# A change to a kernel

A Trainium2 kernel in Tile. Each change is traced through the code before it is run; then its result is given, and at the end why.

## The inputs

From the reference program:

~~~python
D_MODEL = 1024
BATCH = 1
SEQ = 512
DEPTH = 2
HG_HEADS = 4
HG_DK = 128
HG_DV = 128
HG_WIDTH = HG_HEADS * HG_DK
HG_CHUNK = 64
AT_HEADS = 8
AT_KV_HEADS = 2
AT_HEAD_DIM = 64
AT_WIDTH = AT_HEADS * AT_HEAD_DIM
AT_KV_WIDTH = AT_KV_HEADS * AT_HEAD_DIM
WINDOW = 128
ATT_BLOCK = 128
N_BRANCH = 2
D_FF = 2816
N_NORMS = 6
EPS = 1e-6
IN_SIZES = (HG_WIDTH, HG_WIDTH, HG_WIDTH, HG_WIDTH,
            AT_WIDTH, AT_KV_WIDTH, AT_KV_WIDTH, D_MODEL, D_MODEL)
D_IN = sum(IN_SIZES)
IN_SPLITS = tuple(int(v) for v in np.cumsum(IN_SIZES)[:-1])
D_BRANCH = 512
D_MIX = 3 * D_BRANCH
A_HEADS = 4
A_QK_DIM = 64
A_V_DIM = 2 * A_QK_DIM
A_QK_COLS = A_HEADS * 2 * A_QK_DIM
A_V_COLS = A_HEADS * A_V_DIM
B_HEADS = 4
B_QK_DIM = 64
B_V_DIM = 128
B_QK_COLS = B_HEADS * B_QK_DIM
B_V_COLS = B_HEADS * B_V_DIM
RET_CHUNK = 128
ROPE_BASE = 10000.0
C_GROUPS = 4
C_GROUP_DIM = D_BRANCH // C_GROUPS
POOL_WINDOWS = (2, 4, 8, 16)
NUM_BUCKETS = 32
MAX_DISTANCE = 128
Q_BLOCK = 128
def setup_inputs(seed=0):
    out = dict(first_inputs(seed))
    for name, value in second_inputs(seed + 1).items():
        if name != "x":
            out[name + "_2"] = value
    return out
def setup_inputs(seed=0):
    import zlib
    import numpy as np
    out = dict(_drawn_inputs(seed))
    spreads = {}
    factors = {'attn_sinks': 2.673, 'diff_subln_w_2': 5.914, 'pool_scale_2': 2.741, 'rel_bias_2': 5.241}
    for name, (base, spread) in spreads.items():
        noise = np.random.default_rng([zlib.crc32(name.encode()), seed]).standard_normal(out[name].shape)
        drawn = base * np.exp(spread * noise) if base else spread * noise
        out[name] = __import__('jax').numpy.asarray(drawn.astype(out[name].dtype))
    for name, factor in factors.items():
        out[name] = (out[name] * factor).astype(out[name].dtype)
    return out
~~~

## The kernel

This version passes the check below. Parts that the changes do not touch are left out, as marked.

~~~python
import math
from contextlib import ExitStack
import numpy as np
import concourse.bass as bass
import concourse.bacc as bacc
import concourse.tile as tile
from concourse import mybir
from concourse.bass_utils import run_bass_kernel_spmd
from concourse.masks import make_identity
F32 = mybir.dt.float32
F32R = mybir.dt.float32r
AF = mybir.ActivationFunctionType
ALU = mybir.AluOpType
AX = mybir.AxisListType
PSUM = bass.MemoryType.PSUM
DRAM = bass.MemoryType.DRAM
P = 128
T = 512
NT = T // P
KT = 8
EPS = 1e-6
NEG = 1e30
class K:
    pass
def setup(tc, ctx, a):
# ... lines 26 to 28 left out
    k.cp = ctx.enter_context(tc.tile_pool(name="cp", bufs=1))
    k.xp = ctx.enter_context(tc.tile_pool(name="xp", bufs=8))
    k.wp = ctx.enter_context(tc.tile_pool(name="wp", bufs=3))
    k.rp = ctx.enter_context(tc.tile_pool(name="rp", bufs=2))
    k.psA = ctx.enter_context(tc.tile_pool(name="psA", bufs=4, space=PSUM))
    k.psB = ctx.enter_context(tc.tile_pool(name="psB", bufs=4, space=PSUM))
    k.ident = k.cp.tile([P, P], F32, name="ident")
    make_identity(nc, k.ident)
    k.ones = k.cp.tile([P, P], F32, name="ones")
    nc.gpsimd.memset(k.ones, 1.0)
    k.onesr = k.cp.tile([P, P], F32R, name="onesr")
    nc.scalar.copy(k.onesr, k.ones)
    k.eps = k.cp.tile([P, 1], F32, name="eps")
    nc.gpsimd.memset(k.eps, EPS)
    return k
def load_gains(k):
    nc, a = k.nc, k.a
    rows = k.cp.tile([P, P], F32, name="grows")
# ... lines 47 to 60 left out
    pt = psm(k)
    nc.tensor.transpose(pt[:, :n], rows[:n], k.ident[:n, :n])
    k.gT = k.cp.tile([P, P], F32, name="gT")
    nc.vector.tensor_copy(k.gT[:, :n], pt[:, :n])
    k.gTh = k.cp.tile([P, P], F32, name="gTh")
    nc.vector.tensor_scalar(k.gTh[:, :n], k.gT[:, :n], 0.5, None, op0=ALU.mult)
def gains(k, name, idx, n, half=False):
    c = k.gcol[name] + idx * n
    return (k.gTh if half else k.gT)[:, c : c + n]
def psa(k):
    return k.psA.tile([P, T], F32, name="mm", tag="mm")
def psm(k):
    return k.psB.tile([P, T], F32, name="sm", tag="sm")
def mm3(nc, ps, lh, ll, rh, rl, start, stop):
    nc.tensor.matmul(ps, lh, rh, start=start, stop=False)
    nc.tensor.matmul(ps, lh, rl, start=False, stop=False)
    nc.tensor.matmul(ps, ll, rh, start=False, stop=stop)
def load(k, src, n, w=256):
    raw = k.wp.tile([P, 2048], F32, name="raw", tag="raw")
    v = raw[:, : n * w].rearrange("p (k c) -> p k c", k=n)
    k.nc.sync.dma_start(v, src.rearrange("(k p) c -> p k c", p=P))
    return v
def split(k, s):
    n, w = s.shape[1], s.shape[2]
    wh = k.wp.tile([P, 1024], F32R, name="wh", tag="wh")
    wl = k.wp.tile([P, 1024], F32R, name="wl", tag="wl")
    wh = wh[:, : n * w].rearrange("p (k c) -> p k c", k=n)
    wl = wl[:, : n * w].rearrange("p (k c) -> p k c", k=n)
    k.nc.scalar.copy(wh, s)
    k.nc.vector.tensor_tensor(wl, s, wh.bitcast(F32), op=ALU.subtract)
    return wh, wl
def proj(k, ps, w, x):
    wh, wl = w
    xh, xl = x
    n = len(xh)
    for i in range(n):
        mm3(k.nc, ps, wh[:, i], wl[:, i], xh[i], xl[i], i == 0, i == n - 1)
def tiles_of(k, wsrc, x):
    n = len(x[0])
    cols = wsrc.shape[1]
    w = 2048 // n
    for c0 in range(0, cols, w):
        cw = min(w, cols - c0)
        raw = load(k, wsrc[:, c0 : c0 + cw], n, cw)
        for m in range(cw // P):
            ws = split(k, raw[:, :, m * P : (m + 1) * P])
            ps = psa(k)
            proj(k, ps, ws, x)
            yield ps
def token_tiles(k, wsrc, x):
# ... lines 111 to 114 left out
    ps = [psa(k) for _ in range(NT)]
# ... lines 116 to 127 left out
def newacc(k):
    return k.rp.tile([P, T], F32, name="acc", tag="acc")
def accum(k, acc, src, first):
    nc = k.nc
    if first:
        nc.scalar.activation(acc, src, AF.Square)
        return
    sq = k.rp.tile([P, T], F32, name="sq", tag="sq")
    nc.scalar.activation(sq, src, AF.Square)
    nc.gpsimd.tensor_tensor(acc, acc, sq, op=ALU.add)
def stats(k, acc):
    nc = k.nc
    ps = psm(k)
    for j in range(NT):
        nc.tensor.matmul(ps[:, j : j + 1], acc[:, j * P : (j + 1) * P], k.ones[:, 0:1], start=True, stop=True)
    st = k.rp.tile([P, 2, NT], F32, name="st", tag="st")
    rs = k.rp.tile([P, NT], F32, name="rs", tag="rs")
    nc.scalar.activation(rs, ps[:, :NT], AF.Sqrt, scale=1.0 / (KT * P), bias=k.eps[:, 0:1])
    nc.vector.tensor_scalar(st[:, 0], ps[:, :NT], 1.0 / (KT * P), EPS, op0=ALU.mult, op1=ALU.add)
    nc.vector.reciprocal(rs, rs)
    nc.vector.tensor_tensor(st[:, 1], rs, rs, op=ALU.mult)
    nc.vector.scalar_tensor_tensor(st[:, 1], st[:, 1], -0.5, st[:, 0], op0=ALU.mult, op1=ALU.mult)
    nc.vector.scalar_tensor_tensor(rs, st[:, 1], 1.5, rs, op0=ALU.add, op1=ALU.mult)
    dg = k.rp.tile([P, NT, P], F32, name="dg", tag="dg", bufs=1)
    nc.vector.tensor_tensor(dg, k.ident.unsqueeze(1).to_broadcast([P, NT, P]),
                            rs.unsqueeze(2).to_broadcast([P, NT, P]), op=ALU.mult)
    pb = psm(k)
    nc.tensor.matmul(pb, k.ones, dg.rearrange("p a b -> p (a b)"), start=True, stop=True)
    r = k.rp.tile([P, T], F32, name="r", tag="r")
    nc.scalar.copy(r, pb)
    return rs, r
def xhl(k):
    return (k.xp.tile([P, T], F32R, name="xh", tag="xh"), k.xp.tile([P, T], F32R, name="xl", tag="xl"))
def hilo(k, h, l, src, scale=None):
    nc = k.nc
    if scale is None:
        nc.scalar.copy(h, src)
        nc.vector.tensor_tensor(l, src, h.bitcast(F32), op=ALU.subtract)
    else:
        nc.scalar.activation(h, src, AF.Copy, scale=scale)
        nc.vector.scalar_tensor_tensor(l, src, scale, h.bitcast(F32), op0=ALU.mult, op1=ALU.subtract)
def xupdate(k, x32, y, gc, r, gn):
    nc = k.nc
    hs, ls, acc = [], [], newacc(k)
# ... lines 172 to 182 left out
def load_x(k, x):
    nc = k.nc
    x32 = [k.xp.tile([P, T], F32, name="x32", tag="x32") for _ in range(KT)]
    with k.tc.tile_pool(name="xin", bufs=4) as xi:
        xs = []
        for j in range(NT):
            t = xi.tile([P, KT * P], F32, name="xin")
            nc.sync.dma_start(t, x[j * P : (j + 1) * P])
            xs.append(t)
        for i in range(KT):
            pt = psm(k)
# ... lines 194 to 197 left out
def ffn(k, ap, wg, wu, wd, x, r):
# ... lines 199 to 201 left out
    for ti, (m0, n) in enumerate([(0, 8), (8, 8), (16, 6)]):
        ah, al = [], []
        for mp in range(m0, m0 + n, 2):
            rg = load(k, wg[:, mp * P : mp * P + 256], KT)
            ru = load(k, wu[:, mp * P : mp * P + 256], KT)
            for m in range(2):
# ... lines 208 to 212 left out
                g1 = ap.tile([P, T], F32, name="g1", tag="g1", bufs=2)
                nc.vector.tensor_tensor(g1, psg, r, op=ALU.mult)
                nc.scalar.activation(g1, g1, AF.Silu)
                u1 = ap.tile([P, T], F32, name="u1", tag="u1", bufs=2)
                nc.vector.tensor_tensor(u1, psu, r, op=ALU.mult)
                nc.gpsimd.tensor_tensor(u1, u1, g1, op=ALU.mult)
                h = ap.tile([P, T], F32R, name="ah", tag="ah", bufs=8)
                l = ap.tile([P, T], F32R, name="al", tag="al", bufs=8)
# ... lines 221 to 223 left out
        for mp in range(0, KT, 2):
            rd = load(k, wd[m0 * P : (m0 + n) * P, mp * P : mp * P + 256], n)
            for m in range(2):
# ... lines 227 to 229 left out
                if ti == 0:
                    y[i] = ap.tile([P, T], F32, name="y", tag="y", bufs=KT)
# ... lines 232 to 237 left out
def ffn_block(k, x32, x, acc, l, wg, wu, wd, post, gn):
    with k.tc.tile_pool(name="ap", bufs=2) as ap:
        rs, r = stats(k, acc)
        y, yacc = ffn(k, ap, k.a[wg][l], k.a[wu][l], k.a[wd][l], x, r)
        _, r = stats(k, yacc)
        return xupdate(k, x32, y, gains(k, "norm_gains", l * 6 + post, KT, half=True), r, gn)
def gate2(k, tmp, ps, r):
    nc = k.nc
    t = tmp("gt")
    nc.vector.scalar_tensor_tensor(t, ps, 0.5, r, op0=ALU.mult, op1=ALU.mult)
    th = tmp("gth")
    nc.scalar.activation(th, t, AF.Tanh)
    return t, th
def head_norm(k, tmp, o):
    nc = k.nc
    sq = k.rp.tile([P, T], F32, name="sq", tag="sq")
    nc.scalar.activation(sq, o, AF.Square)
    h, l = tmp("hnh", F32R), tmp("hnl", F32R)
    hilo(k, h, l, sq)
    ps = psm(k)
    nc.tensor.matmul(ps, k.onesr, h, start=True, stop=False)
    nc.tensor.matmul(ps, k.onesr, l, start=False, stop=True)
    nc.scalar.activation(sq, ps, AF.Ln, scale=1.0 / P, bias=k.eps[:, 0:1])
    nc.scalar.activation(sq, sq, AF.Exp, scale=-0.5)
    return sq
def silu_gate(k, tmp, ps, r):
    t, th = gate2(k, tmp, ps, r)
    k.nc.vector.scalar_tensor_tensor(t, th, 1.0, t, op0=ALU.add, op1=ALU.mult)
    return t
def gated_norm(k, tmp, po, gcol, ps, r, oh, ol):
    nc = k.nc
    t = silu_gate(k, tmp, ps, r)
    n = head_norm(k, tmp, po)
    nc.gpsimd.tensor_tensor(po, po, n, op=ALU.mult)
    if gcol is None:
        nc.gpsimd.tensor_tensor(po, po, t, op=ALU.mult)
    else:
        nc.vector.scalar_tensor_tensor(po, po, gcol, t, op0=ALU.mult, op1=ALU.mult)
    hilo(k, oh, ol, po)
def maker(pool, bufs):
    return lambda name, dt=F32: pool.tile([P, T], dt, name=name, tag="tmp" + ("r" if dt is F32R else ""), bufs=bufs)
# ... lines 279 to 293 left out
def softplus_tail(k, t, src, bias=0.0):
    nc = k.nc
    if isinstance(bias, float):
        nc.scalar.activation(t, src, AF.Abs)
    else:
        nc.scalar.activation(t, src, AF.Identity, bias=bias)
        nc.scalar.activation(t, t, AF.Abs)
    nc.scalar.activation(t, t, AF.Exp, scale=-1.0)
    nc.scalar.activation(t, t, AF.Ln, bias=k.ones[:, 0:1])
    return t
def hgrn(k, x, rs, r, l, ox):
    nc, a, tc = k.nc, k.a, k.tc
    w = a["w_in"][l]
    with ExitStack() as st:
        p = st.enter_context(tc.tile_pool(name="hg", bufs=2))
        tmp = maker(p, 4)
        m = p.tile([P, 9 * P], F32R, name="cm", bufs=1)
        mk = p.tile([P, 8 * P], F32, name="cmk", bufs=1)
# ... lines 312 to 316 left out
        if l > 0:
            lb = p.tile([P, 6, 4], F32, name="lb", bufs=1)
            c1, L, n1, lnlb, lnoml = (lb[:, i] for i in (0, 1, 2, 3, 4))
            src = a["hgrn_lower_bounds"].rearrange("l (h p) -> (l h) p", p=P)
            hb = p.tile([8, P], F32, name="hb", bufs=1)
            nc.gpsimd.dma_start(hb, src)
            pt = psm(k)
            nc.tensor.transpose(pt[:, :8], hb, k.ident[:8, :8])
            nc.vector.tensor_copy(n1, pt[:, :4])
            nc.vector.tensor_tensor(c1, n1, pt[:, 4:8], op=ALU.subtract)
# ... lines 327 to 333 left out
        for j, ps in enumerate(token_tiles(k, w[:, 1024:1536], x)):
            t = p.tile([P, T], F32, name="v", bufs=NT)
# ... lines 336 to 339 left out
        for h in range(4):
            hs = slice(h * P, (h + 1) * P)
            z = tmp("z")
            nc.vector.tensor_tensor(z, next(fgen), r, op=ALU.mult)
            L = softplus_tail(k, tmp("L"), z)
            kT = p.tile([P, T], F32, name="kT")
# ... lines 346 to 351 left out
            if l > 0:
                L = softplus_tail(k, tmp("L"), z, c1[:, h : h + 1])
                nc.vector.tensor_scalar(z, z, c1[:, h : h + 1], 0.0, op0=ALU.add, op1=ALU.max)
                nc.vector.scalar_tensor_tensor(z, z, lnlb[:, h : h + 1], L, op0=ALU.add, op1=ALU.add)
            pt = psm(k)
            for c in range(NT):
                nc.tensor.transpose(pt[:, c * P : (c + 1) * P], z[:, c * P : (c + 1) * P], k.ident)
            gh = p.tile([P, T], F32R, name="gh")
            gl = p.tile([P, T], F32R, name="gl")
            hilo(k, gh, gl, pt)
            pt = psm(k)
            for c in range(NT - 1):
# ... lines 364 to 367 left out
            nc.scalar.activation(kdT[:, : 3 * P], pt[:, : 3 * P], AF.Exp)
            nc.vector.tensor_tensor(kdT[:, : 3 * P], kdT[:, : 3 * P], kT[:, : 3 * P], op=ALU.mult)
            pt = psm(k)
            for c in range(NT - 1):
                nc.tensor.transpose(pt[:, c * P : (c + 1) * P], kdT[:, c * P : (c + 1) * P], k.ident)
            kd = p.tile([P, 3 * P], F32, name="kd")
            nc.scalar.copy(kd, pt[:, : 3 * P])
            t, th = gate2(k, tmp, next(qgen), r)
            q = p.tile([P, T], F32, name="q")
            nc.vector.scalar_tensor_tensor(q, th, 1.0, t, op0=ALU.add, op1=ALU.mult)
            o = ox[h]
            state = None
            for c in range(NT):
                cs = slice(c * P, (c + 1) * P)
                e = p.tile([P, 8, P], F32, name="e", bufs=2)
                for b in range(2):
                    ps = psm(k)
                    nc.tensor.matmul(ps, gh[:, cs], m[:, b * T : (b + 1) * T], start=True, stop=False)
                    nc.tensor.matmul(ps, gl[:, cs], m[:, b * T : (b + 1) * T], start=False, stop=True)
                    nc.scalar.activation(e[:, b * 4 : b * 4 + 4].rearrange("p a b -> p (a b)"), ps, AF.Exp)
                kc, qc = kT[:, cs], q[:, cs]
                xl_ = p.tile([P, 7, P], F32, name="xl_")
                nc.vector.tensor_tensor(xl_, e[:, 0:7], kc.unsqueeze(1).to_broadcast([P, 7, P]), op=ALU.mult)
                if 0 < c < NT - 1:
                    gend = p.tile([P, 1], F32, name="gend")
                    nc.gpsimd.tensor_copy(gend, e[:, 7, P - 1 : P])
                nc.vector.tensor_tensor(e, e, qc.unsqueeze(1).to_broadcast([P, 8, P]), op=ALU.mult)
                sm = p.tile([P, 8, P], F32, name="sm_")
                for b in range(2):
                    ps = psm(k)
                    for i in range(4):
                        n = b * 4 + i
                        d = ps[:, i * P : (i + 1) * P]
                        if n < 7:
                            nc.tensor.matmul(d, xl_[:, n], e[:, n], start=True, stop=True)
                        else:
                            nc.tensor.matmul(d, kc, qc, start=True, stop=True)
                    nc.vector.tensor_tensor(sm[:, b * 4 : b * 4 + 4].rearrange("p a b -> p (a b)"), ps,
                                            mk[:, b * T : (b + 1) * T], op=ALU.mult)
                nc.gpsimd.tensor_tensor(sm[:, 0:4], sm[:, 0:4], sm[:, 4:8], op=ALU.add)
                nc.gpsimd.tensor_tensor(sm[:, 0:2], sm[:, 0:2], sm[:, 2:4], op=ALU.add)
                nc.gpsimd.tensor_tensor(sm[:, 0], sm[:, 0], sm[:, 1], op=ALU.add)
                ps = psm(k)
                nc.tensor.matmul(ps[:, :P], v[c][:, hs], sm[:, 0], start=True, stop=(c == 0))
                if c > 0:
                    nc.tensor.matmul(ps[:, :P], state, e[:, 7], start=False, stop=True)
                nc.scalar.copy(o[:, cs], ps[:, :P])
                if c < NT - 1:
                    ps = psm(k)
                    nc.tensor.matmul(ps[:, :P], kd[:, cs], v[c][:, hs], start=True, stop=True)
                    ns = p.tile([P, P], F32, name="ns", bufs=3)
                    if c == 0:
                        nc.scalar.copy(ns, ps[:, :P])
                    else:
                        nc.vector.scalar_tensor_tensor(ns, state, gend, ps[:, :P], op0=ALU.mult, op1=ALU.add)
                    state = ns
def attn_consts():
    d = (np.arange(P)[:, None] + P - np.arange(2 * P)[None, :]).astype(np.float32)
    return {"c_dm": np.where((d >= 0) & (d < P), d, np.float32(NEG))}
def window_attention(k, x, rs, r, l, oh, ol):
    nc, a, tc = k.nc, k.a, k.tc
    w = a["w_in"][l]
    H = 64
    with ExitStack() as st:
        p = st.enter_context(tc.tile_pool(name="at", bufs=2))
        dm = p.tile([P, 2 * P], F32, name="dm", bufs=1)
        nc.gpsimd.dma_start(dm, a["c_dm"])
        sink = p.tile([P, 8], F32, name="sink", bufs=1)
        src = a["attn_sinks"]
        nc.gpsimd.dma_start(sink, bass.AP(src.tensor, src.offset + l * 8, [[0, P], [1, 8]]))
        vh = p.tile([P, NT, P], F32R, name="vh", bufs=1)
        vl = p.tile([P, NT, P], F32R, name="vl", bufs=1)
        for j, ps in enumerate(token_tiles(k, w[:, 2688:2816], x)):
            hilo(k, vh[:, j], vl[:, j], ps, rs[:, j : j + 1])
        kh, kl = [], []
        for ps in tiles_of(k, w[:, 2560:2688], x):
            t = p.tile([P, T], F32, name="tq", bufs=1)
            nc.vector.tensor_tensor(t, ps, r, op=ALU.mult)
            for b in (0, 1):
                s = slice(b * H, b * H + H)
                o = slice(H - b * H, 2 * H - b * H)
                h_ = p.tile([P, T], F32R, name="kh", bufs=2)
                l_ = p.tile([P, T], F32R, name="kl", bufs=2)
# ... lines 451 to 457 left out
        for g in range(2):
            qs = []
            for i in range(2):
                t = p.tile([P, T], F32, name="tq", bufs=1)
                nc.vector.scalar_tensor_tensor(t, next(qgen), 0.125, r, op0=ALU.mult, op1=ALU.mult)
                for b in (0, 1):
                    s = slice(b * H, b * H + H)
                    o = slice(H - b * H, 2 * H - b * H)
                    qt = p.tile([P, T], F32R, name="qs", bufs=4)
# ... lines 467 to 469 left out
            for j in range(NT):
                k0 = 0 if j > 0 else P
                nk = 2 * P - k0
                s = p.tile([P, 4, 2 * P], F32, name="s")
                sv = s[:, :, k0:]
                for hp in range(2):
                    ps = psm(k)
# ... lines 477 to 485 left out
                sc = p.tile([P, 3, 4], F32, name="sc")
# ... lines 487 to 496 left out
                nc.vector.reciprocal(den, den)
                nc.vector.tensor_tensor(sv, sv, den.unsqueeze(2).to_broadcast([P, 4, nk]), op=ALU.mult)
                po = psm(k)
                blocks = [0, 1] if j > 0 else [1]
                for b in blocks:
                    pt = psm(k)
                    for i in range(4):
                        nc.tensor.transpose(pt[:, i * P : (i + 1) * P], s[:, i, b * P : (b + 1) * P], k.ident)
                    th = p.tile([P, T], F32R, name="pth")
                    tl = p.tile([P, T], F32R, name="ptl")
# ... lines 507 to 516 left out
def branch_gate(k, tmp, wb, o, wg, x, r, m, first):
    nc = k.nc
    for i, (pg, py) in enumerate(zip(tiles_of(k, wg, x), tiles_of(k, wb, o))):
        t, th = gate2(k, tmp, pg, r)
        if first:
            nc.vector.scalar_tensor_tensor(m[i], th, 1.0, py, op0=ALU.add, op1=ALU.mult)
        else:
            nc.vector.scalar_tensor_tensor(t, th, 1.0, py, op0=ALU.add, op1=ALU.mult)
            nc.vector.tensor_tensor(m[i], m[i], t, op=ALU.add)
def mixer1(k, x32, x, acc, l, gn):
# ... lines 527 to 529 left out
    with ExitStack() as st:
        p = st.enter_context(tc.tile_pool(name="m1", bufs=1, side="right"))
        parts = lambda t: [t[:, i] for i in range(4)]
        with tc.tile_pool(name="m1x", bufs=4) as px:
            ox = [px.tile([P, T], F32, name="ox") for _ in range(4)]
            hgrn(k, x, rs, r, l, ox)
            hh = p.tile([P, 4, T], F32R, name="hh")
            hl = p.tile([P, 4, T], F32R, name="hl")
            hg = gains(k, "hgrn_head_gain", l, 1)
            with tc.tile_pool(name="m1g", bufs=1) as pg:
# ... lines 540 to 542 left out
        pm = st.enter_context(tc.tile_pool(name="m1m", bufs=KT))
        m = [pm.tile([P, T], F32, name="m") for _ in range(KT)]
        with tc.tile_pool(name="m1a", bufs=1) as pa:
            tmp = maker(pa, 3)
            oh = pa.tile([P, 4, T], F32R, name="oh")
            ol = pa.tile([P, 4, T], F32R, name="ol")
# ... lines 549 to 559 left out
        for i, ps in enumerate(tiles_of(k, a["w_out"][l], (mh, ml))):
# ... lines 561 to 563 left out
        _, r = stats(k, yacc)
        return xupdate(k, x32, y, gains(k, "norm_gains", l * 6 + 3, KT), r, gn)
NB, HALF, MAXE, MAXD = 32, 16, 8, 128
SW = 896
POOLW = (2, 4, 8, 16)
# ... lines 569 to 591 left out
def bias_strips(k, dram):
    nc, a, tc = k.nc, k.a, k.tc
    with tc.tile_pool(name="bs", bufs=1) as p:
        oneh = p.tile([NB, 1024], F32, name="oneh")
        nc.gpsimd.dma_start(oneh, a["c_onehot"])
        rb = p.tile([NB, 4], F32, name="rb")
        nc.gpsimd.dma_start(rb, a["rel_bias_2"])
        flip = p.tile([P, P], F32, name="flip")
        nc.gpsimd.dma_start(flip, a["c_flip"])
        vec = p.tile([4, 1024], F32, name="vec")
        for b in range(2):
            ps = psm(k)
            nc.tensor.matmul(ps[:4], rb, oneh[:, b * T : (b + 1) * T], start=True, stop=True)
            nc.scalar.copy(vec[:, b * T : (b + 1) * T], ps[:4])
        vd = dram.tile([4, 1024], F32, name="vd")
        nc.gpsimd.dma_start(vd, vec)
        out = dram.tile([4, P, SW], F32, name="strips")
        for h in range(4):
            hk = p.tile([P, SW], F32, name="hk", bufs=2)
            nc.gpsimd.dma_start(hk, bass.AP(vd.tensor, vd.offset + h * 1024, [[1, P], [1, SW]]))
            t = p.tile([P, SW], F32, name="strip", bufs=2)
            for b in range(2):
                ps = psm(k)
                nc.tensor.matmul(ps[:, : SW // 2], flip, hk[:, b * 448 : b * 448 + 448], start=True, stop=True)
                nc.scalar.copy(t[:, b * 448 : b * 448 + 448], ps[:, :448])
            nc.gpsimd.dma_start(out[h], t)
    return out
def branch_out(k, pool, wo, o, x32):
    nc = k.nc
    for i, ps in enumerate(tiles_of(k, wo, o)):
        nc.vector.tensor_tensor(x32[i], x32[i], ps, op=ALU.add)
def diff_attention(k, x, rs, r, l, strips, x32):
    nc, a, tc = k.nc, k.a, k.tc
    w = a["w_in_2"][l]
    H = 64
    lam_init = 0.8 - 0.6 * math.exp(-0.3 * l)
    with ExitStack() as st:
        p = st.enter_context(tc.tile_pool(name="da", bufs=2))
        tmp = maker(p, 2)
        dl = p.tile([P, 4, H], F32, name="dl", bufs=1)
        src = a["diff_lambda_2"]
        nc.gpsimd.dma_start(dl, bass.AP(src.tensor, src.offset + l * 4 * H, [[0, P], [H, 4], [1, H]]))
        lam = p.tile([P, 4], F32, name="lam", bufs=1)
# ... lines 635 to 639 left out
        gcol = p.tile([P, 1], F32, name="gcol", bufs=1)
        nc.vector.tensor_scalar(gcol, gains(k, "diff_subln_w_2", l, 1), 1.0 - lam_init, None, op0=ALU.mult)
        vh = p.tile([P, NT, T], F32R, name="vh", bufs=1)
        vl = p.tile([P, NT, T], F32R, name="vl", bufs=1)
        for j, ps in enumerate(token_tiles(k, w[:, 1024:1536], x)):
# ... lines 645 to 647 left out
        for h, (pq, pk) in enumerate(zip(tiles_of(k, w[:, 0:512], x), tiles_of(k, w[:, 512:1024], x))):
            qs, kh, kl = [], [], []
            strip = p.tile([P, SW], F32, name="strip")
            nc.gpsimd.dma_start(strip, strips[h])
            t = p.tile([P, T], F32, name="tq", bufs=1)
            nc.vector.scalar_tensor_tensor(t, pq, 0.125, r, op0=ALU.mult, op1=ALU.mult)
            for b in (0, 1):
                s = slice(b * H, b * H + H)
                o = slice(H - b * H, 2 * H - b * H)
                qt = p.tile([P, T], F32R, name="qs", bufs=3)
# ... lines 658 to 660 left out
            t = p.tile([P, T], F32, name="tq", bufs=1)
            nc.vector.tensor_tensor(t, pk, r, op=ALU.mult)
            for b in (0, 1):
                s = slice(b * H, b * H + H)
                o = slice(H - b * H, 2 * H - b * H)
                h_ = p.tile([P, T], F32R, name="kh", bufs=3)
                l_ = p.tile([P, T], F32R, name="kl", bufs=3)
# ... lines 668 to 673 left out
            th = p.tile([P, NT, T], F32R, name="th", bufs=1)
            tl = p.tile([P, NT, T], F32R, name="tl", bufs=1)
            for j in range(NT):
                sc = p.tile([P, 4], F32, name="sc", bufs=4)
                es = []
                for b in range(2):
                    ps = psm(k)
                    nc.tensor.matmul(ps, qs[b][:, j * P : (j + 1) * P], kh[b], start=True, stop=False)
                    nc.tensor.matmul(ps, qs[b][:, j * P : (j + 1) * P], kl[b], start=False, stop=True)
                    e = p.tile([P, T], F32, name="e%d" % b, bufs=2 - b)
# ... lines 684 to 691 left out
                nc.vector.tensor_scalar(es[1], es[1], sc[:, 3:4], None, op0=ALU.mult)
                nc.vector.scalar_tensor_tensor(es[0], es[0], sc[:, 2:3], es[1], op0=ALU.mult, op1=ALU.subtract)
                pt = psm(k)
                for i in range(NT):
# ... lines 696 to 698 left out
            po = psm(k)
# ... lines 700 to 702 left out
            o = p.tile([P, T], F32, name="o")
            nc.scalar.copy(o, po)
            pg = next(gate)
            oh = p.tile([P, T], F32R, name="oh", bufs=4)
            ol = p.tile([P, T], F32R, name="ol", bufs=4)
# ... lines 708 to 711 left out
def retention(k, x, rs, r, l, x32):
    nc, a, tc = k.nc, k.a, k.tc
    w = a["w_in_2"][l]
    H = 64
    with ExitStack() as st:
        p = st.enter_context(tc.tile_pool(name="re", bufs=2))
        tmp = maker(p, 2)
        cos = p.tile([P, T], F32, name="cos", bufs=1)
        sin = p.tile([P, T], F32, name="sin", bufs=1)
        swap = p.tile([P, P], F32, name="swap", bufs=1)
        rel = p.tile([P, SW], F32, name="rel", bufs=1)
# ... lines 723 to 726 left out
        lg = p.tile([P, 8], F32, name="lg", bufs=1)
        src = a["ret_decay_logit_2"]
        nc.gpsimd.dma_start(lg, bass.AP(src.tensor, src.offset + l * 8, [[0, P], [1, 8]]))
        tail = softplus_tail(k, p.tile([P, 8], F32, name="lgt", bufs=1), lg)
        nc.vector.scalar_tensor_tensor(lg, lg, 0.0, tail, op0=ALU.min, op1=ALU.subtract)
        nc.vector.tensor_scalar(lg[:, 4:8], lg[:, 4:8], -1.0, None, op0=ALU.mult)
        vh = p.tile([P, NT, T], F32R, name="vh", bufs=1)
        vl = p.tile([P, NT, T], F32R, name="vl", bufs=1)
        for j, ps in enumerate(token_tiles(k, w[:, 2560:3072], x)):
# ... lines 736 to 740 left out
        for hp in range(2):
            rot = []
            for gen, sc in ((tq, 1.0), (tk, 0.125)):
                t = p.tile([P, T], F32, name="t")
                nc.vector.scalar_tensor_tensor(t, next(gen), sc, r, op0=ALU.mult, op1=ALU.mult)
                ps = psm(k)
                nc.tensor.matmul(ps, swap, t, start=True, stop=True)
                t2 = p.tile([P, T], F32, name="t2")
# ... lines 749 to 752 left out
            for b in (0, 1):
# ... lines 754 to 756 left out
                ks = p.tile([P, T], F32R, name="ks")
                qh = p.tile([P, T], F32R, name="qh")
                ql = p.tile([P, T], F32R, name="ql")
# ... lines 760 to 765 left out
                d = p.tile([P, SW], F32, name="d")
                d2 = p.tile([P, SW], F32, name="d2", bufs=1)
# ... lines 768 to 771 left out
                po = psm(k)
                for i in range(NT):
                    ps = psm(k)
# ... lines 775 to 777 left out
                    t = p.tile([P, T], F32, name="wt")
                    nc.vector.tensor_tensor(t, ps, d[:, c0 : c0 + T], op=ALU.mult)
                    th = p.tile([P, T], F32R, name="wth")
                    tl = p.tile([P, T], F32R, name="wtl")
# ... lines 782 to 784 left out
                t = p.tile([P, T], F32, name="o")
                nc.scalar.copy(t, po)
                oh = p.tile([P, T], F32R, name="oh", bufs=4)
                ol = p.tile([P, T], F32R, name="ol", bufs=4)
# ... lines 789 to 792 left out
def pooling(k, x, r, l, x32):
    nc, a, tc = k.nc, k.a, k.tc
    w = a["w_in_2"][l]
    PAD = 16
    with ExitStack() as st:
        p = st.enter_context(tc.tile_pool(name="po", bufs=2))
        tmp = maker(p, 2)
        cnt = p.tile([P, 4, T], F32, name="cnt", bufs=1)
        src = a["c_cnt"]
        nc.gpsimd.dma_start(cnt, bass.AP(src.tensor, src.offset, [[0, P], [T, 4], [1, T]]))
        pw = p.tile([P, 4, P], F32, name="pw", bufs=1)
# ... lines 804 to 807 left out
        for g, (pu, pg) in enumerate(zip(tiles_of(k, w[:, 3584:4096], x), tiles_of(k, w[:, 4096:4608], x))):
            v = POOLW[g]
            u = p.tile([P, T + 2 * PAD], F32, name="u")
# ... lines 811 to 814 left out
            while n < v:
                nx = p.tile([P, T + 2 * PAD], F32, name="pa")
# ... lines 817 to 820 left out
            t = p.tile([P, T], F32, name="pt")
            nc.gpsimd.tensor_tensor(t, cur[:, s0 : s0 + T], cnt[:, g], op=ALU.mult)
            nc.gpsimd.tensor_tensor(t, t, u[:, PAD : PAD + T], op=ALU.subtract)
            h_ = p.tile([P, T], F32R, name="ph")
            l_ = p.tile([P, T], F32R, name="pl")
            hilo(k, h_, l_, t)
            ps = psm(k)
            mm3(nc, ps, pwh[:, g], pwl[:, g], h_, l_, True, True)
            gt = silu_gate(k, tmp, pg, r)
            o = p.tile([P, T], F32, name="o")
            nc.vector.scalar_tensor_tensor(o, ps, pscale[:, g : g + 1], gt, op0=ALU.mult, op1=ALU.mult)
            oh = p.tile([P, T], F32R, name="oh", bufs=4)
            ol = p.tile([P, T], F32R, name="ol", bufs=4)
# ... lines 834 to 837 left out
def mixer2(k, x32, x, acc, l, gn, strips):
    rs, r = stats(k, acc)
    diff_attention(k, x, rs, r, l, strips, x32)
    retention(k, x, rs, r, l, x32)
    pooling(k, x, r, l, x32)
    return xupdate(k, x32, None, None, None, gn)
def final(k, x32, acc, out):
    nc, a, tc = k.nc, k.a, k.tc
    rs, r = stats(k, acc)
    with tc.tile_pool(name="fin", bufs=2) as p:
        fw = p.tile([P, KT * P], F32, name="fw", bufs=1)
        src = a["final_norm_w_2"]
        nc.gpsimd.dma_start(fw, bass.AP(src.tensor, src.offset, [[0, P], [1, KT * P]]))
        for j in range(NT):
            o = p.tile([P, KT * P], F32, name="o")
            for b in range(2):
                ps = psm(k)
# ... lines 855 to 859 left out
def consts():
    return {**hgrn_consts(), **attn_consts(), **mixer2_consts()}
def build(tc, a, out):
    with ExitStack() as ctx:
        k = setup(tc, ctx, a)
        dram = ctx.enter_context(tc.tile_pool(name="dr", bufs=1, space=DRAM))
# ... lines 866 to 879 left out
def kernel(**inputs):
# ... lines 881 to 884 left out
    for name, v in arrs.items():
        arrays[f"in_{name}"] = v
        aps[name] = nc.dram_tensor(f"in_{name}", v.shape, mybir.dt.from_np(v.dtype), kind="ExternalInput").ap()
    aps["x"] = aps["x"].rearrange("b s d -> (b s) d")
    out = nc.dram_tensor("out_0", (1, T, KT * P), F32, kind="ExternalOutput").ap()
# ... lines 890 to 894 left out
~~~

## The check

Each version is built for the chip and then run in the instruction-level simulator with its race detector on. The run must end, and the outputs must be finite and agree with the reference within bounds. A version can fail by a data race, a semaphore race, a deadlock, NaN or inf, wrong values, a read of memory that it has not written, or a refusal by the build. The simulator fills memory that was never written with NaN and refuses most reads of bytes that still belong to an earlier tile. Tile gives a tile its slot at its first write; tiles of one tag take their slots in the order in which the code first writes them, while other ready work may be reordered; a deadlock over slots is found when the kernel is built.

## Change 1, to the kernel above

~~~diff
--- before.py
+++ after.py
@@ -30,8 +30,7 @@
     k.xp = ctx.enter_context(tc.tile_pool(name="xp", bufs=8))
     k.wp = ctx.enter_context(tc.tile_pool(name="wp", bufs=3))
     k.rp = ctx.enter_context(tc.tile_pool(name="rp", bufs=2))
-    k.psA = ctx.enter_context(tc.tile_pool(name="psA", bufs=4, space=PSUM))
-    k.psB = ctx.enter_context(tc.tile_pool(name="psB", bufs=4, space=PSUM))
+    k.ps = ctx.enter_context(tc.tile_pool(name="ps", bufs=1, space=PSUM))
     k.ident = k.cp.tile([P, P], F32, name="ident")
     make_identity(nc, k.ident)
     k.ones = k.cp.tile([P, P], F32, name="ones")
@@ -58,7 +57,7 @@
         nc.sync.dma_start(rows[n : n + c], src)
         k.gcol[name] = n
         n += c
-    pt = psm(k)
+    pt = bank(k, "sm")
     nc.tensor.transpose(pt[:, :n], rows[:n], k.ident[:n, :n])
     k.gT = k.cp.tile([P, P], F32, name="gT")
     nc.vector.tensor_copy(k.gT[:, :n], pt[:, :n])
@@ -67,10 +66,11 @@
 def gains(k, name, idx, n, half=False):
     c = k.gcol[name] + idx * n
     return (k.gTh if half else k.gT)[:, c : c + n]
+BANKS = {"mm": 3, "d": 2, "s": 2, "sm": 1}
+def bank(k, tag):
+    return k.ps.tile([P, T], F32, name=tag, tag=tag, bufs=BANKS[tag])
 def psa(k):
-    return k.psA.tile([P, T], F32, name="mm", tag="mm")
-def psm(k):
-    return k.psB.tile([P, T], F32, name="sm", tag="sm")
+    return bank(k, "mm")
 def mm3(nc, ps, lh, ll, rh, rl, start, stop):
     nc.tensor.matmul(ps, lh, rh, start=start, stop=False)
     nc.tensor.matmul(ps, lh, rl, start=False, stop=False)
@@ -112,7 +112,7 @@
     xh, xl = x
     w = wsrc.shape[1]
     kw = 1024 // w
-    ps = [psa(k) for _ in range(NT)]
+    ps = [psa(k) for _ in range(NT - 1)] + [bank(k, "sm")]
     for c in range(0, KT, 2 * kw):
         n = min(2 * kw, KT - c)
         raw = load(k, wsrc[c * P : (c + n) * P], n, w)
@@ -137,7 +137,7 @@
     nc.gpsimd.tensor_tensor(acc, acc, sq, op=ALU.add)
 def stats(k, acc):
     nc = k.nc
-    ps = psm(k)
+    ps = bank(k, "sm")
     for j in range(NT):
         nc.tensor.matmul(ps[:, j : j + 1], acc[:, j * P : (j + 1) * P], k.ones[:, 0:1], start=True, stop=True)
     st = k.rp.tile([P, 2, NT], F32, name="st", tag="st")
@@ -151,7 +151,7 @@
     dg = k.rp.tile([P, NT, P], F32, name="dg", tag="dg", bufs=1)
     nc.vector.tensor_tensor(dg, k.ident.unsqueeze(1).to_broadcast([P, NT, P]),
                             rs.unsqueeze(2).to_broadcast([P, NT, P]), op=ALU.mult)
-    pb = psm(k)
+    pb = bank(k, "sm")
     nc.tensor.matmul(pb, k.ones, dg.rearrange("p a b -> p (a b)"), start=True, stop=True)
     r = k.rp.tile([P, T], F32, name="r", tag="r")
     nc.scalar.copy(r, pb)
@@ -190,7 +190,7 @@
             nc.sync.dma_start(t, x[j * P : (j + 1) * P])
             xs.append(t)
         for i in range(KT):
-            pt = psm(k)
+            pt = bank(k, "s")
             for j in range(NT):
                 nc.tensor.transpose(pt[:, j * P : (j + 1) * P], xs[j][:, i * P : (i + 1) * P], k.ident)
             nc.vector.tensor_copy(x32[i], pt)
@@ -254,7 +254,7 @@
     nc.scalar.activation(sq, o, AF.Square)
     h, l = tmp("hnh", F32R), tmp("hnl", F32R)
     hilo(k, h, l, sq)
-    ps = psm(k)
+    ps = bank(k, "d")
     nc.tensor.matmul(ps, k.onesr, h, start=True, stop=False)
     nc.tensor.matmul(ps, k.onesr, l, start=False, stop=True)
     nc.scalar.activation(sq, ps, AF.Ln, scale=1.0 / P, bias=k.eps[:, 0:1])
@@ -320,7 +320,7 @@
             src = a["hgrn_lower_bounds"].rearrange("l (h p) -> (l h) p", p=P)
             hb = p.tile([8, P], F32, name="hb", bufs=1)
             nc.gpsimd.dma_start(hb, src)
-            pt = psm(k)
+            pt = bank(k, "sm")
             nc.tensor.transpose(pt[:, :8], hb, k.ident[:8, :8])
             nc.vector.tensor_copy(n1, pt[:, :4])
             nc.vector.tensor_tensor(c1, n1, pt[:, 4:8], op=ALU.subtract)
@@ -337,8 +337,8 @@
             v.append(t)
         fgen = tiles_of(k, w[:, 512:1024], x)
         qgen = tiles_of(k, w[:, 0:512], x)
-        for h in range(4):
-            hs = slice(h * P, (h + 1) * P)
+        heads = [None] * 4
+        def prologue(h):
             z = tmp("z")
             nc.vector.tensor_tensor(z, next(fgen), r, op=ALU.mult)
             L = softplus_tail(k, tmp("L"), z)
@@ -353,13 +353,13 @@
                 L = softplus_tail(k, tmp("L"), z, c1[:, h : h + 1])
                 nc.vector.tensor_scalar(z, z, c1[:, h : h + 1], 0.0, op0=ALU.add, op1=ALU.max)
                 nc.vector.scalar_tensor_tensor(z, z, lnlb[:, h : h + 1], L, op0=ALU.add, op1=ALU.add)
-            pt = psm(k)
+            pt = bank(k, "sm")
             for c in range(NT):
                 nc.tensor.transpose(pt[:, c * P : (c + 1) * P], z[:, c * P : (c + 1) * P], k.ident)
             gh = p.tile([P, T], F32R, name="gh")
             gl = p.tile([P, T], F32R, name="gl")
             hilo(k, gh, gl, pt)
-            pt = psm(k)
+            pt = bank(k, "sm")
             for c in range(NT - 1):
                 cs = slice(c * P, (c + 1) * P)
                 nc.tensor.matmul(pt[:, cs], gh[:, cs], m[:, 8 * P :], start=True, stop=False)
@@ -367,7 +367,7 @@
             kdT = tmp("kdT")
             nc.scalar.activation(kdT[:, : 3 * P], pt[:, : 3 * P], AF.Exp)
             nc.vector.tensor_tensor(kdT[:, : 3 * P], kdT[:, : 3 * P], kT[:, : 3 * P], op=ALU.mult)
-            pt = psm(k)
+            pt = bank(k, "sm")
             for c in range(NT - 1):
                 nc.tensor.transpose(pt[:, c * P : (c + 1) * P], kdT[:, c * P : (c + 1) * P], k.ident)
             kd = p.tile([P, 3 * P], F32, name="kd")
@@ -375,52 +375,77 @@
             t, th = gate2(k, tmp, next(qgen), r)
             q = p.tile([P, T], F32, name="q")
             nc.vector.scalar_tensor_tensor(q, th, 1.0, t, op0=ALU.add, op1=ALU.mult)
-            o = ox[h]
-            state = None
-            for c in range(NT):
-                cs = slice(c * P, (c + 1) * P)
-                e = p.tile([P, 8, P], F32, name="e", bufs=2)
-                for b in range(2):
-                    ps = psm(k)
-                    nc.tensor.matmul(ps, gh[:, cs], m[:, b * T : (b + 1) * T], start=True, stop=False)
-                    nc.tensor.matmul(ps, gl[:, cs], m[:, b * T : (b + 1) * T], start=False, stop=True)
-                    nc.scalar.activation(e[:, b * 4 : b * 4 + 4].rearrange("p a b -> p (a b)"), ps, AF.Exp)
-                kc, qc = kT[:, cs], q[:, cs]
-                xl_ = p.tile([P, 7, P], F32, name="xl_")
-                nc.vector.tensor_tensor(xl_, e[:, 0:7], kc.unsqueeze(1).to_broadcast([P, 7, P]), op=ALU.mult)
-                if 0 < c < NT - 1:
-                    gend = p.tile([P, 1], F32, name="gend")
-                    nc.gpsimd.tensor_copy(gend, e[:, 7, P - 1 : P])
-                nc.vector.tensor_tensor(e, e, qc.unsqueeze(1).to_broadcast([P, 8, P]), op=ALU.mult)
-                sm = p.tile([P, 8, P], F32, name="sm_")
-                for b in range(2):
-                    ps = psm(k)
-                    for i in range(4):
-                        n = b * 4 + i
-                        d = ps[:, i * P : (i + 1) * P]
-                        if n < 7:
-                            nc.tensor.matmul(d, xl_[:, n], e[:, n], start=True, stop=True)
-                        else:
-                            nc.tensor.matmul(d, kc, qc, start=True, stop=True)
-                    nc.vector.tensor_tensor(sm[:, b * 4 : b * 4 + 4].rearrange("p a b -> p (a b)"), ps,
-                                            mk[:, b * T : (b + 1) * T], op=ALU.mult)
-                nc.gpsimd.tensor_tensor(sm[:, 0:4], sm[:, 0:4], sm[:, 4:8], op=ALU.add)
-                nc.gpsimd.tensor_tensor(sm[:, 0:2], sm[:, 0:2], sm[:, 2:4], op=ALU.add)
-                nc.gpsimd.tensor_tensor(sm[:, 0], sm[:, 0], sm[:, 1], op=ALU.add)
-                ps = psm(k)
-                nc.tensor.matmul(ps[:, :P], v[c][:, hs], sm[:, 0], start=True, stop=(c == 0))
-                if c > 0:
-                    nc.tensor.matmul(ps[:, :P], state, e[:, 7], start=False, stop=True)
-                nc.scalar.copy(o[:, cs], ps[:, :P])
-                if c < NT - 1:
-                    ps = psm(k)
-                    nc.tensor.matmul(ps[:, :P], kd[:, cs], v[c][:, hs], start=True, stop=True)
-                    ns = p.tile([P, P], F32, name="ns", bufs=3)
-                    if c == 0:
-                        nc.scalar.copy(ns, ps[:, :P])
+            heads[h] = (gh, gl, kT, kd, q)
+        es, xs, gends, states = {}, {}, {}, {}
+        def decays(h, c):
+            gh, gl = heads[h][:2]
+            cs = slice(c * P, (c + 1) * P)
+            e = p.tile([P, 8, P], F32, name="e", bufs=3)
+            for b in range(2):
+                ps = bank(k, "d")
+                nc.tensor.matmul(ps, gh[:, cs], m[:, b * T : (b + 1) * T], start=True, stop=False)
+                nc.tensor.matmul(ps, gl[:, cs], m[:, b * T : (b + 1) * T], start=False, stop=True)
+                nc.scalar.activation(e[:, b * 4 : b * 4 + 4].rearrange("p a b -> p (a b)"), ps, AF.Exp)
+            es[h, c] = e
+        def scale(h, c):
+            kT, kd, q = heads[h][2:]
+            cs = slice(c * P, (c + 1) * P)
+            e = es[h, c]
+            xk = p.tile([P, 7, P], F32, name="xk")
+            nc.vector.tensor_tensor(xk, e[:, 0:7], kT[:, cs].unsqueeze(1).to_broadcast([P, 7, P]), op=ALU.mult)
+            if 0 < c < NT - 1:
+                gends[h, c] = p.tile([P, 1], F32, name="gend", bufs=3)
+                nc.gpsimd.tensor_copy(gends[h, c], e[:, 7, P - 1 : P])
+            nc.vector.tensor_tensor(e, e, q[:, cs].unsqueeze(1).to_broadcast([P, 8, P]), op=ALU.mult)
+            xs[h, c] = xk
+        sms = {}
+        def scores(h, c):
+            kT, kd, q = heads[h][2:]
+            cs = slice(c * P, (c + 1) * P)
+            e, xk = es[h, c], xs[h, c]
+            sm = p.tile([P, 8, P], F32, name="scores")
+            for b in range(2):
+                ps = bank(k, "s")
+                for i in range(4):
+                    n = b * 4 + i
+                    d = ps[:, i * P : (i + 1) * P]
+                    if n < 7:
+                        nc.tensor.matmul(d, xk[:, n], e[:, n], start=True, stop=True)
                     else:
-                        nc.vector.scalar_tensor_tensor(ns, state, gend, ps[:, :P], op0=ALU.mult, op1=ALU.add)
-                    state = ns
+                        nc.tensor.matmul(d, kT[:, cs], q[:, cs], start=True, stop=True)
+                nc.vector.tensor_tensor(sm[:, b * 4 : b * 4 + 4].rearrange("p a b -> p (a b)"), ps,
+                                        mk[:, b * T : (b + 1) * T], op=ALU.mult)
+            nc.gpsimd.tensor_tensor(sm[:, 0:4], sm[:, 0:4], sm[:, 4:8], op=ALU.add)
+            nc.gpsimd.tensor_tensor(sm[:, 0:2], sm[:, 0:2], sm[:, 2:4], op=ALU.add)
+            nc.gpsimd.tensor_tensor(sm[:, 0], sm[:, 0], sm[:, 1], op=ALU.add)
+            sms[h, c] = sm
+        def outputs(h, c):
+            gh, gl, kT, kd, q = heads[h]
+            cs, hs = slice(c * P, (c + 1) * P), slice(h * P, (h + 1) * P)
+            state = states.get(h)
+            ps = bank(k, "sm")
+            nc.tensor.matmul(ps[:, :P], v[c][:, hs], sms[h, c][:, 0], start=True, stop=(c == 0))
+            if c > 0:
+                nc.tensor.matmul(ps[:, :P], state, es[h, c][:, 7], start=False, stop=True)
+            nc.scalar.copy(ox[h][:, cs], ps[:, :P])
+            if c < NT - 1:
+                ps = bank(k, "sm")
+                nc.tensor.matmul(ps[:, :P], kd[:, cs], v[c][:, hs], start=True, stop=True)
+                ns = p.tile([P, P], F32, name="ns", bufs=3)
+                if c == 0:
+                    nc.scalar.copy(ns, ps[:, :P])
+                else:
+                    nc.vector.scalar_tensor_tensor(ns, state, gends[h, c], ps[:, :P], op0=ALU.mult, op1=ALU.add)
+                states[h] = ns
+        units = [(h, c) for h in range(4) for c in range(NT)]
+        stages = (decays, scale, scores, outputs)
+        prologue(0)
+        for i in range(len(units) + 3):
+            if i % NT == 0 and i // NT + 1 < 4:
+                prologue(i // NT + 1)
+            for n, f in enumerate(stages):
+                if 0 <= i - n < len(units):
+                    f(*units[i - n])
 def attn_consts():
     d = (np.arange(P)[:, None] + P - np.arange(2 * P)[None, :]).astype(np.float32)
     return {"c_dm": np.where((d >= 0) & (d < P), d, np.float32(NEG))}
@@ -473,7 +498,7 @@
                 s = p.tile([P, 4, 2 * P], F32, name="s")
                 sv = s[:, :, k0:]
                 for hp in range(2):
-                    ps = psm(k)
+                    ps = bank(k, "s")
                     for i in range(2):
                         h = hp * 2 + i
                         o = ps[:, i * 2 * P : i * 2 * P + nk]
@@ -496,10 +521,10 @@
                 nc.vector.tensor_tensor(den, den, es, op=ALU.add)
                 nc.vector.reciprocal(den, den)
                 nc.vector.tensor_tensor(sv, sv, den.unsqueeze(2).to_broadcast([P, 4, nk]), op=ALU.mult)
-                po = psm(k)
+                po = bank(k, "sm")
                 blocks = [0, 1] if j > 0 else [1]
                 for b in blocks:
-                    pt = psm(k)
+                    pt = bank(k, "d")
                     for i in range(4):
                         nc.tensor.transpose(pt[:, i * P : (i + 1) * P], s[:, i, b * P : (b + 1) * P], k.ident)
                     th = p.tile([P, T], F32R, name="pth")
@@ -528,11 +553,11 @@
     w = a["w_in"][l]
     rs, r = stats(k, acc)
     with ExitStack() as st:
-        p = st.enter_context(tc.tile_pool(name="m1", bufs=1, side="right"))
         parts = lambda t: [t[:, i] for i in range(4)]
         with tc.tile_pool(name="m1x", bufs=4) as px:
             ox = [px.tile([P, T], F32, name="ox") for _ in range(4)]
             hgrn(k, x, rs, r, l, ox)
+            p = st.enter_context(tc.tile_pool(name="m1", bufs=1, side="right"))
             hh = p.tile([P, 4, T], F32R, name="hh")
             hl = p.tile([P, 4, T], F32R, name="hl")
             hg = gains(k, "hgrn_head_gain", l, 1)
@@ -600,7 +625,7 @@
         nc.gpsimd.dma_start(flip, a["c_flip"])
         vec = p.tile([4, 1024], F32, name="vec")
         for b in range(2):
-            ps = psm(k)
+            ps = bank(k, "d")
             nc.tensor.matmul(ps[:4], rb, oneh[:, b * T : (b + 1) * T], start=True, stop=True)
             nc.scalar.copy(vec[:, b * T : (b + 1) * T], ps[:4])
         vd = dram.tile([4, 1024], F32, name="vd")
@@ -611,7 +636,7 @@
             nc.gpsimd.dma_start(hk, bass.AP(vd.tensor, vd.offset + h * 1024, [[1, P], [1, SW]]))
             t = p.tile([P, SW], F32, name="strip", bufs=2)
             for b in range(2):
-                ps = psm(k)
+                ps = bank(k, "d")
                 nc.tensor.matmul(ps[:, : SW // 2], flip, hk[:, b * 448 : b * 448 + 448], start=True, stop=True)
                 nc.scalar.copy(t[:, b * 448 : b * 448 + 448], ps[:, :448])
             nc.gpsimd.dma_start(out[h], t)
@@ -677,7 +702,7 @@
                 sc = p.tile([P, 4], F32, name="sc", bufs=4)
                 es = []
                 for b in range(2):
-                    ps = psm(k)
+                    ps = bank(k, "s")
                     nc.tensor.matmul(ps, qs[b][:, j * P : (j + 1) * P], kh[b], start=True, stop=False)
                     nc.tensor.matmul(ps, qs[b][:, j * P : (j + 1) * P], kl[b], start=False, stop=True)
                     e = p.tile([P, T], F32, name="e%d" % b, bufs=2 - b)
@@ -691,12 +716,12 @@
                 nc.vector.tensor_tensor(sc[:, 3:4], sc[:, 3:4], lam[:, 2:3], op=ALU.mult)
                 nc.vector.tensor_scalar(es[1], es[1], sc[:, 3:4], None, op0=ALU.mult)
                 nc.vector.scalar_tensor_tensor(es[0], es[0], sc[:, 2:3], es[1], op0=ALU.mult, op1=ALU.subtract)
-                pt = psm(k)
+                pt = bank(k, "d")
                 for i in range(NT):
                     nc.tensor.transpose(pt[:, i * P : (i + 1) * P], es[0][:, i * P : (i + 1) * P], k.ident)
                 pv = pt.rearrange("p (a b) -> p a b", a=NT)
                 hilo(k, th[:, :, j * P : (j + 1) * P], tl[:, :, j * P : (j + 1) * P], pv)
-            po = psm(k)
+            po = bank(k, "sm")
             for i in range(NT):
                 vs = slice(h * P, (h + 1) * P)
                 mm3(nc, po, vh[:, i, vs], vl[:, i, vs], th[:, i], tl[:, i], i == 0, i == NT - 1)
@@ -743,7 +768,7 @@
             for gen, sc in ((tq, 1.0), (tk, 0.125)):
                 t = p.tile([P, T], F32, name="t")
                 nc.vector.scalar_tensor_tensor(t, next(gen), sc, r, op0=ALU.mult, op1=ALU.mult)
-                ps = psm(k)
+                ps = bank(k, "d")
                 nc.tensor.matmul(ps, swap, t, start=True, stop=True)
                 t2 = p.tile([P, T], F32, name="t2")
                 nc.vector.tensor_tensor(t2, ps, sin, op=ALU.mult)
@@ -769,9 +794,9 @@
                 nc.vector.tensor_scalar(d2, rel, 0.0, lg[:, 4 + h : 5 + h], op0=ALU.min, op1=ALU.mult)
                 nc.gpsimd.tensor_tensor(d, d, d2, op=ALU.add)
                 nc.scalar.activation(d, d, AF.Exp)
-                po = psm(k)
+                po = bank(k, "sm")
                 for i in range(NT):
-                    ps = psm(k)
+                    ps = bank(k, "s")
                     nc.tensor.matmul(ps, ks[:, i * P : (i + 1) * P], qh, start=True, stop=False)
                     nc.tensor.matmul(ps, ks[:, i * P : (i + 1) * P], ql, start=False, stop=True)
                     c0 = 384 - i * P
@@ -824,7 +849,7 @@
             h_ = p.tile([P, T], F32R, name="ph")
             l_ = p.tile([P, T], F32R, name="pl")
             hilo(k, h_, l_, t)
-            ps = psm(k)
+            ps = bank(k, "sm")
             mm3(nc, ps, pwh[:, g], pwl[:, g], h_, l_, True, True)
             gt = silu_gate(k, tmp, pg, r)
             o = p.tile([P, T], F32, name="o")
@@ -851,7 +876,7 @@
         for j in range(NT):
             o = p.tile([P, KT * P], F32, name="o")
             for b in range(2):
-                ps = psm(k)
+                ps = bank(k, "d")
                 for i in range(4):
                     nc.tensor.transpose(ps[:, i * P : (i + 1) * P], x32[b * 4 + i][:, j * P : (j + 1) * P], k.ident)
                 nc.vector.scalar_tensor_tensor(o[:, b * T : (b + 1) * T], ps, rs[:, j : j + 1],
~~~

### Trace

1. Hunks in order.
- setup: `psA` and `psB` (4 bufs each) become one PSUM pool `ps`.
- load_gains: `pt` moves to tag `sm`.
- helpers: `BANKS = {"mm": 3, "d": 2, "s": 2, "sm": 1}`, `bank`, and `psa` on `mm`; `psm` goes.
- token_tiles: three `mm` tiles plus one `sm`.
- stats: `ps` and `pb` on `sm`. load_x: `pt` on `s`. head_norm: `ps` on `d`.
- hgrn lower bounds: `pt` on `sm`.
- hgrn heads: the loop becomes `prologue(h)` plus four stages `decays`, `scale`, `scores`, `outputs` over 16 units, skewed by one step each; `e` goes to 3 bufs, `gend` to 3; `xl_`/`sm_` become `xk`/`scores`; PSUM tags `d`, `s`, `sm`.
- window_attention: `s`, `sm`, `d`. mixer1: pool `m1` is opened after `hgrn`.
- bias_strips: `d`. diff_attention: `s`, `d`, `sm`. retention: `d`, `sm`, `s`. pooling: `sm`. final: `d`.

2. PSUM space. A [128, 512] fp32 tile is 2048 bytes per partition, one bank. 3 + 2 + 2 + 1 = 8 banks, and the Trainium skill gives 8 banks per partition. Both old pools together also had 8. The pool fits exactly.

3. Names. Every printed `psm(k)` call is replaced. Left-out lines of hgrn, ffn and others are unchanged by the diff; whether one of them calls `psm` is not visible, and no weight is put on that. Inside `prologue`, `L` is assigned before its use, and `heads[h] = (gh, gl, kT, kd, q)` comes after all five tiles are made. `prologue(0)` runs before the first `decays`.

4. token_tiles with one `sm`. Can the fourth tile wait for ever? The earlier `sm` tiles are `ps` and `pb` of stats, read by `nc.scalar.activation(rs, ps[:, :NT], ...)`, the scaling of `st`, and `nc.scalar.copy(r, pb)`. None of these needs a token tile, so the bank frees. On a second call the fourth tile of the first was consumed in the loop over `j`. Closed by those reads.

5. hgrn schedule by hand. `prologue(0)` runs, then:
- i=0: `prologue(1)`, decays(0,0).
- i=1: decays(0,1), scale(0,0).
- i=2: decays(0,2), scale(0,1), scores(0,0).
- i=3: decays(0,3), scale(0,2), scores(0,1), outputs(0,0).
- i=4: `4 % NT == 0` and 4//4+1 = 2 < 4, so `prologue(2)` comes first; then decays(1,0), scale(0,3), scores(0,2), outputs(0,1).
- i=5: decays(1,1), scale(1,0), scores(0,3), outputs(0,2).
- i=6: outputs(0,3).
Thus `prologue(2)` is written while three outputs of head 0 are still to come.

6. Slots that `prologue(2)` needs. `gh`, `gl`, `kT`, `kd` and `q` have no `bufs`, so they take the pool's `tc.tile_pool(name="hg", bufs=2)`. Heads 0 and 1 hold both slots of each tag; head 2 needs head 0's. For `gh` and `gl`, the readers outside the prologue are decays(0,0) to decays(0,3), all written by i=3 and needing only `d` banks and `e` slots. Does decays(0,3) find an `e` slot? With 3 bufs it needs e(0,0), whose last reader is outputs(0,0), written at i=3 as well, after decays(0,3). outputs(0,0) uses `sm` tiles that follow those of `prologue(1)`, and `prologue(1)` only takes second slots. That part resolves, so `gh` and `gl` of head 2 get their slots.

7. `kd` of head 2. The lines are
`pt = bank(k, "sm")`, the transposes of `kdT` into it, then `nc.scalar.copy(kd, pt[:, : 3 * P])`.
The third `sm` tile of the prologue keeps the only `sm` bank until that copy reads it. The copy is the first write of `kd` number 3 and needs the slot of kd(0). Readers of kd(0): `nc.tensor.matmul(ps[:, :P], kd[:, cs], v[c][:, hs], ...)` in outputs(0,0), outputs(0,1) and outputs(0,2). The latter two are written at i=4 and i=5, after `prologue(2)`. Each opens with `ps = bank(k, "sm")`.

8. Can outputs(0,1) be moved ahead of the prologue's third `sm` tile? Tiles of one tag are first written in code order, and that transpose tile precedes outputs(0,1)'s tile. So outputs(0,1)'s `sm` tile comes after the transpose tile and needs its bank. Cycle: copy to kd(2) waits for kd(0); kd(0) waits for outputs(0,1) and outputs(0,2); these wait for the one `sm` bank; the bank waits for the copy to kd(2). Nothing else frees either slot.

9. A second path through `kT`. kT(2) needs the slot of kT(0), last read in scores(0,3) by `nc.tensor.matmul(d, kT[:, cs], q[:, cs], ...)`. scores(0,3) writes the fourth `scores` tile, default 2 bufs, so it needs the slot of scores(0,1), read by outputs(0,1). outputs(0,1) needs its `sm` tile after the prologue's third one, whose transposes read `kdT` after it is multiplied by kT(2). The write of kT itself lies in left-out lines, but it must precede that multiply. The cycle closes here too, even before the copy of step 7 is reached.

10. Did the old order have this? There, every read of kd(0) came in head 0's own loop, before head 1's prologue, and `sm` had 4 banks. The change brings `prologue(2)` ahead of outputs(0,1) and reduces the bank count to one, leaving `kd` and `kT` at 2 slots.

11. Remaining places. In window_attention, `po` on `sm` is held while `pt` uses `d`, no nested `sm`. diff_attention takes `po` after the `j` loop; retention holds `po` on `sm` while `ps` uses `s`. pooling uses one `sm` tile and frees it by the scaling into `o`. branch_gate has two `mm` tiles live at a time out of three. The moved `m1` pool is entered before `hh` and `hl` are made, and its late opening leaves the 16 KiB of `hh` and `hl` out of the span of hgrn, while one more `e` costs 4 KiB. Operand kinds are the same as before: GpSimd touches no PSUM, and PSUM is read by ScalarE and VectorE.

12. Weighing. The cycle rests on printed lines: one `sm` bank, two `kd` slots, code order of `sm` tiles, and the place of `prologue(2)` at i=4. It holds on every schedule and would be met when slots are assigned in the build, before any simulation, in layer 0's hgrn. No other fault was found in the visible lines. The forecast is a deadlock over slots.

Verdict before the run: it deadlocks (chance of passing: 4 in 100).

### Result

The version deadlocked.

~~~text
DeadlockException: Deadlock detected!
Tile e_3155 (needed by I-3159, InstActivation from kernel.py::388) is waiting for a slot of tag 'e' (without tag= or offset=, a tile's tag is its name) of pool 'hg' (bufs=3); all of that tag's slots are held by e_2973, e_2985, e_3015.
Tile d_3192 (needed by I-3193, InstMatmult from kernel.py::386) is waiting for a slot of tag 'd' (without tag= or offset=, a tile's tag is its name) of pool 'ps' (bufs=2); all of that tag's slots are held by d_3156, d_3160.
Tile scores_3203 (needed by I-3209, InstTensorTensor from kernel.py::416) is waiting for a slot of tag 'scores' (without tag= or offset=, a tile's tag is its name) of pool 'hg' (bufs=2); all of that tag's slots are held by scores_3029, scores_3167.
Tile sm_3183 (needed by I-3184, InstMatmult from kernel.py::427) is waiting for a slot of tag 'sm' (without tag= or offset=, a tile's tag is its name) of pool 'ps' (bufs=1); all of that tag's slots are held by sm_3112.
Tile kd_3116 (needed by I-3117, InstTensorCopy from kernel.py::374) is waiting for a slot of tag 'kd' (without tag= or offset=, a tile's tag is its name) of pool 'hg' (bufs=2); all of that tag's slots are held by kd_2826, kd_2927.
Tile kT_3333 (needed by I-3334, InstTensorScalarPtr from kernel.py::346) is waiting for a slot of tag 'kT' (without tag= or offset=, a tile's tag is its name) of pool 'hg' (bufs=2); all of that tag's slots are held by kT_2900, kT_3089.
Tile mm_3853 (needed by I-3854, InstMatmult from kernel.py::75) is waiting for a slot of tag 'mm' (without tag= or offset=, a tile's tag is its name) of pool 'ps' (bufs=3); all of that tag's slots are held by mm_3366, mm_3753, mm_3802.
Tile wh_4090 (needed by I-4092, InstTensorCopy from kernel.py::89) is waiting for a slot of tag 'wh' (without tag= or offset=, a tile's tag is its name) of pool 'wp' (bufs=3); all of that tag's slots are held by wh_3849, wh_3898, wh_3980.
[cut]
~~~

## Trying a fix

Steps 7 and 8 found it. `kd_3116` is head 2's `kd`; `kd_2826` and `kd_2927` belong to heads 0 and 1. `sm_3112` is the bank held for its copy, and `sm_3183` is the first tile of outputs(0,1). A repair needs a third `kd` slot, so that the copy empties the bank.

~~~diff
--- before.py
+++ after.py
@@ -371,5 +371,5 @@
             for c in range(NT - 1):
                 nc.tensor.transpose(pt[:, c * P : (c + 1) * P], kdT[:, c * P : (c + 1) * P], k.ident)
-            kd = p.tile([P, 3 * P], F32, name="kd")
+            kd = p.tile([P, 3 * P], F32, name="kd", bufs=3)
             nc.scalar.copy(kd, pt[:, : 3 * P])
             t, th = gate2(k, tmp, next(qgen), r)
~~~

Head 2's copy takes the third slot and frees the `sm` bank; head 3 takes head 0's slot, last read at i=5. `kT` and `q` keep two slots: their last readers, the matmuls of scores(0,3), need no `sm` bank and no fourth `scores` tile. The extra `kd` costs 1.5 KiB per partition, against 16 KiB moved out of hgrn and 4 KiB added by `e`. A later hidden fault is the remaining risk, and it is small. Chance of passing: 88 in 100.

The patched version passed the check.

The run confirms that a third `kd` slot breaks the cycle and that no second fault stops the check; the patched version was not run on a chip. The patch cures the fault and adds no order. It gives up 1.5 KiB per partition and keeps the order in which the stages are written. The try's "A repair needs a third `kd` slot" is too strict: by the code, writing `prologue(2)` after outputs(0,2) would also end this cycle. No run tested the patched version's other hunks alone, such as the late `m1` pool.

## Why change 1 failed

The rule that decides the case stands with the check: tiles of one tag are first written in code order. With one `sm` bank, outputs(0,1) therefore cannot pass the prologue's last transpose tile, and that tile cannot be emptied while its copy lacks a slot. Before the change, every reader of a head's `kd` was written before the next head's prologue, and the small tiles shared four banks.

On a chip. The build stops while the instructions are being ordered, so no program exists and nothing reaches a chip.

The trace in hindsight. Steps 5, 7 and 8 decided it. Step 9 is false: "The cycle closes here too, even before the copy of step 7 is reached". kT(0) is last read by a matmul of scores(0,3) into an `s` bank, which needs no `scores` slot; only the multiplies do, and the first of them, I-3209, is the wait of `scores_3203`. The message agrees: `kT_2900` and `kT_3089` hold the slots and `kT_3333` waits, so head 2 had its `kT`. The patched version confirms it again, since it passed with two `kT` slots. Step 9 also rested on left-out lines for the write of `kT`.

Step 6 names a wrong reader: outputs(0,0) does not read e(0,0), because `if c > 0:` guards the matmul on `es[h, c][:, 7]`. The last reader of e(0,0) is scores(0,0), written at i=2, so the conclusion of that step stands. Step 4 rested in part on left-out lines of `token_tiles`. Its list of the earlier `sm` tiles is also too short: `pt` of `load_gains` is one, emptied by `nc.vector.tensor_copy(k.gT[:, :n], pt[:, :n])`, and between the calls of `token_tiles` in `hgrn` and `window_attention` come those of the heads, where the deadlock lies. Step 3's doubt about unprinted `psm` calls is settled by the patched version, which passed without a `psm`.

To carry over. When a change moves work earlier in the code or leaves a tag fewer slots, find each place where a tile that holds the last free slot of its tag is emptied into a tile whose old slot is still used by later-written work that needs a slot of the first tag. A slot is freed after its actual last use, so check whether that instruction itself needs the tile presumed to block it.
